# A change to a kernel

A Trainium2 kernel in raw Bass. Each change is traced through the code before it is run; then its result is given, and at the end why.

## The inputs

From the reference program:

~~~python
D_MODEL = 1024
BATCH = 1
SEQ = 512
DEPTH = 1
DEC_BATCH = 8
DEC_SEQ = 8
PAST_LEN = 4096
PAGE_SIZE = 128
N_HEADS = 8
HEAD_DIM = 64
D_ATTN = N_HEADS * HEAD_DIM
D_CONV = 512
CONV_W = 31
N_IDX_HEADS = 8
IDX_DIM = 32
TOPK_MAX = 256
D_FF = 2816
ROPE_THETA = 10000.0
EPS = 1e-6
Q_BLOCK = 128
IDX_W_SCALE = (N_IDX_HEADS * IDX_DIM) ** -0.5
SPLIT_SIZES = [D_CONV, D_CONV, D_ATTN, D_ATTN, D_ATTN, N_IDX_HEADS * IDX_DIM, IDX_DIM, N_IDX_HEADS, D_MODEL, D_MODEL]
P_IN = sum(SPLIT_SIZES)
SPLIT_AT = [int(i) for i in np.cumsum(SPLIT_SIZES)[:-1]]
kernel_name = "macaron_conv_dsa_hybrid_step"
_drawn_inputs = setup_inputs
def setup_inputs(seed: int = 0) -> dict:
    key = jax.random.key(seed)
    ks = jax.random.split(key, 32)
    n_pages = PAST_LEN // PAGE_SIZE
    n_phys = (DEC_BATCH * n_pages * 5) // 4
    def nrm(k, shape, scale):
        return jax.random.normal(k, shape, jnp.float32) * scale
    def gain(k, shape):
        return 1.0 + 0.05 * jax.random.normal(k, shape, jnp.float32)
    perm = jax.random.permutation(ks[6], n_phys)[:DEC_BATCH * n_pages]
    return {
        "x_prompt": nrm(ks[0], (BATCH, SEQ, D_MODEL), 1.0),
        "x_sample": nrm(ks[1], (DEC_BATCH, DEC_SEQ, D_MODEL), 1.0),
        "cache_k": nrm(ks[2], (DEPTH, n_phys, PAGE_SIZE, N_HEADS, HEAD_DIM), 1.0),
        "cache_v": nrm(ks[3], (DEPTH, n_phys, PAGE_SIZE, N_HEADS, HEAD_DIM), 1.0),
        "cache_idx_k": nrm(ks[4], (DEPTH, n_phys, PAGE_SIZE, IDX_DIM), 1.0),
        "state_conv": nrm(ks[5], (DEPTH, DEC_BATCH, CONV_W - 1, D_CONV), 0.5),
        "page_table": perm.reshape(DEC_BATCH, n_pages).astype(jnp.int32),
        "g_ffn1": gain(ks[7], (DEPTH, D_MODEL)),
        "w_ffn1_in": nrm(ks[8], (DEPTH, D_MODEL, 2 * D_FF), D_MODEL ** -0.5),
        "w_ffn1_out": nrm(ks[9], (DEPTH, D_FF, D_MODEL), D_FF ** -0.5),
        "g_mix": gain(ks[10], (DEPTH, D_MODEL)),
        "w_in": nrm(ks[11], (DEPTH, D_MODEL, P_IN), D_MODEL ** -0.5),
        "g_q": gain(ks[12], (DEPTH, HEAD_DIM)),
        "g_k": gain(ks[13], (DEPTH, HEAD_DIM)),
        "w_dw": nrm(ks[14], (DEPTH, CONV_W, D_CONV), CONV_W ** -0.5),
        "b_dw": nrm(ks[15], (DEPTH, D_CONV), 0.02),
        "g_cln": gain(ks[16], (DEPTH, D_CONV)),
        "b_cln": nrm(ks[17], (DEPTH, D_CONV), 0.02),
        "w_cout": nrm(ks[18], (DEPTH, D_CONV, D_MODEL), D_CONV ** -0.5),
        "w_aout": nrm(ks[19], (DEPTH, D_ATTN, D_MODEL), D_ATTN ** -0.5),
        "w_o": nrm(ks[20], (DEPTH, D_MODEL, D_MODEL), D_MODEL ** -0.5),
        "g_ffn2": gain(ks[21], (DEPTH, D_MODEL)),
        "w_ffn2_in": nrm(ks[22], (DEPTH, D_MODEL, 2 * D_FF), D_MODEL ** -0.5),
        "w_ffn2_out": nrm(ks[23], (DEPTH, D_FF, D_MODEL), D_FF ** -0.5),
    }
def setup_inputs(seed=0):
    import zlib
    import numpy as np
    out = dict(_drawn_inputs(seed))
    spreads = {}
    factors = {'g_q': 8.0, 'b_dw': 4.428, 'g_cln': 3.105, 'b_cln': 8.0, 'g_ffn2': 2.868}
    for name, (base, spread) in spreads.items():
        noise = np.random.default_rng([zlib.crc32(name.encode()), seed]).standard_normal(out[name].shape)
        drawn = base * np.exp(spread * noise) if base else spread * noise
        out[name] = __import__('jax').numpy.asarray(drawn.astype(out[name].dtype))
    for name, factor in factors.items():
        out[name] = (out[name] * factor).astype(out[name].dtype)
    return out
~~~

## The kernel

This version passes the check below. Parts that the changes do not touch are left out, as marked.

~~~python
from contextlib import ExitStack
import numpy as np
import concourse.bass as bass
from concourse import mybir
ALU = mybir.AluOpType
ACT = mybir.ActivationFunctionType
AX = mybir.AxisListType
F32 = mybir.dt.float32
F32R = mybir.dt.float32r
BF16 = mybir.dt.bfloat16
I32 = mybir.dt.int32
P = 128
D = 1024
SEQ, NSEQ, NEW = 512, 8, 8
NS = NSEQ * NEW
NT = NS + SEQ
HALF = NT // 2
KD = D // P
# ... lines 19 to 32 left out
EPS = 1e-6
# ... lines 34 to 48 left out
def constants():
# ... lines 50 to 75 left out
    slot = np.arange(P)
    c["jslot"] = np.stack([16 * (slot // 8) + 8 * h + slot % 8 for h in range(2)], axis=1).astype(np.float32)
# ... lines 78 to 85 left out
def hybrid_step(nc, inp, con, out):
    ctx = ExitStack()
    with ctx:
        base0 = 16512
        used = {}
        def place(off, items):
            res = []
            for name, shape, dt in items:
                size = int(np.prod(shape[1:])) * (2 if dt == BF16 else 4)
                size = (size + 31) // 32 * 32
                assert off + size <= 229344, (name, off, size)
                res.append(nc.alloc_sbuf_tensor_at(name, list(shape), dt, offset=off))
                used[name] = (off, size)
                off += size
            return res, off
        (xT, h_hi, h_lo, w_raw, w_hi, w_lo, rstd, ident, ones, g1c, gmc, g2c, causal, ptile), arena = place(base0, [
            ("xT", (P, KD, NT), F32), ("h_hi", (P, KD, NT), F32R), ("h_lo", (P, KD, NT), F32R),
            ("w_raw", (P, 2, 1024), F32), ("w_hi", (P, 2, 1024), F32R), ("w_lo", (P, 2, 1024), F32R),
            ("rstd", (P, NT), F32), ("ident", (P, P), F32), ("ones", (P, P), F32),
# ... lines 105 to 111 left out
        (a_hi, a_lo, silu_g, prod_t), _ = place(arena, [
            ("a_hi", (P, KF, NT), F32R), ("a_lo", (P, KF, NT), F32R), ("silu_g", (P, 2, NT), F32), ("prod_t", (P, 2, NT), F32)])
        (sq, hf, xnat), _ = place(arena, [("sq", (P, KD, NT), F32), ("hf", (P, 3, NT), F32), ("xnat", (P, TB, D), F32)])
        (vns, vnp, qTp, kTp, qTs, kTs, iT, wisc, S, attT, idxT), m1 = place(arena, [
            ("vns", (NS, DA), F32), ("vnp", (P, 4, DA), F32), ("qTp", (P, KA, SEQ), F32), ("kTp", (P, KA, SEQ), F32),
            ("qTs", (P, KA, NS), F32), ("kTs", (P, KA, NS), F32), ("iT", (P, 3, NT), F32),
            ("wisc", (P, TB, IH), F32), ("S", (P, WIDTH), F32), ("attT", (P, KA, NT), F32), ("idxT", (P, 2, NS), I32)])
        (ring,), _ = place(used["vnp"][0], [("ring", (P, RING, 1024), F32)])
        (a1h, silu1, prod1), e_ = place(used["vnp"][0], [("a1h", (P, 8, SEQ), F32R), ("silu1", (P, 2, SEQ), F32), ("prod1", (P, 2, SEQ), F32)])
        assert e_ <= used["qTs"][0]
        (a1l,), _ = place(m1, [("a1l", (P, 8, SEQ), F32R)])
        (xs, hTs, tmps), e_ = place(used["S"][0], [("xs", (NS, D), F32), ("hTs", (P, KD, NS), F32), ("tmps", (NS, 512), F32)])
        assert e_ <= used["attT"][0]
# ... lines 125 to 132 stand in the diff
        (U_p, yacc), _ = place(m1, [("U_p", (P, KC, CW - 1 + SEQ), F32), ("yacc", (P, KC, NT), F32)])
        (rp,), e_ = place(used["yacc"][0], [("rp", (P, 4, SEQ), F32)])
        (idxn,), _ = place(used["yacc"][0], [("idxn", (P, 4, NI), F32)])
        m2 = m1 + 4 * 2 * NT * 4
        assert e_ <= m2
        (kn,), _ = place(used["yacc"][0], [("kn", (P, 4, DA), F32)])
        (gate_a,), _ = place(used["h_hi"][0], [("gate_a", (P, 4, 2, NT), F32)])
        (wn,), _ = place(used["w_raw"][0], [("wn", (P, 6, 1024), F32)])
        (h32,), _ = place(used["h_lo"][0], [("h32", (P, KD, NT), F32)])
        (c_hi, c_lo), _ = place(used["h_lo"][0], [("c_hi", (P, KC, NT), F32R), ("c_lo", (P, KC, NT), F32R)])
# ... lines 143 to 150 left out
        (hns,), _ = place(used["a_s"][0], [("hns", (NS, D), F32)])
# ... lines 152 to 162 left out
        (ptb, ptf, dpt, cend, prl, pgs), e_ = place(lookups, [
            ("ptb", (P, NSEQ * NPAGE), I32), ("ptf", (P, NSEQ * NPAGE), F32), ("dpt", (P, NSEQ * NPAGE), F32),
            ("cend", (P, 16), F32), ("prl", (P, 2, P), F32), ("pgs", (P, 2, NS), F32)])
        assert e_ <= used["attT"][0] + used["attT"][1]
        (kv, G, qb, kprod, sgb, U_s, nlog), _ = place(m2, [
            ("kv", (P, KV, 2, DA), F32), ("G", (P, 16, NS), F32), ("qb", (P, 4, DA), F32), ("kprod", (P, 2, DA), F32),
            ("sgb", (P, 2, NT), F32), ("U_s", (P, KC, NSEQ, CW - 1 + NEW), F32), ("nlog", (NS, H, NS), F32)])
        (L, zq), e_ = place(used["qb"][0], [("L", (NS, H, TOPK_S + NS), F32), ("zq", (P, 4, 2, 56), F32)])
        assert e_ <= used["sgb"][0]
        (pT, pnT, mz), e_ = place(used["L"][0], [("pT", (P, 2, H, NS), F32), ("pnT", (NS, H, NS), F32), ("mz", (P, 2, DA), F32)])
        assert e_ <= used["zq"][0]
        (conv_mean, ysq), _ = place(used["sgb"][0], [("conv_mean", (P, NT), F32), ("ysq", (P, KC, NT), F32)])
        (stn, unat), e_ = place(used["attT"][0], [("stn", (120, 2, DC), F32), ("unat", (P, 2, DC), F32)])
        assert e_ <= used["attT"][0] + used["attT"][1]
        (bias_new, m8, headmask, qsel), e_ = place(used["S"][0], [
            ("bias_new", (P, 3, SEQ), F32), ("m8", (P, 8), F32), ("headmask", (P, DA), F32), ("qsel", (P, 16), F32)])
        assert e_ <= used["attT"][0]
        (ropetp, ropeip, iro), e_ = place(used["attT"][0], [
            ("ropetp", (P, TB, HD), F32), ("ropeip", (P, TB, ID), F32), ("iro", (P, 4, 12, ID), F32)])
        assert e_ <= used["attT"][0] + used["attT"][1]
        (pTp, gpack), e_ = place(used["iT"][0], [("pTp", (P, 2, 4, P), F32), ("gpack", (P, KC, NS), F32)])
        assert e_ <= used["wisc"][0]
        (Lp, Pp, mzb), e_ = place(used["h_lo"][0], [("Lp", (P, 2, SEQ), F32), ("Pp", (P, 4, SEQ), F32), ("mzb", (P, 2, DA), F32)])
        assert e_ <= used["w_raw"][0]
        (t_hi, t_lo), _ = place(used["vns"][0], [("t_hi", (P, KA, NT), F32R), ("t_lo", (P, KA, NT), F32R)])
        (m_hi, m_lo), _ = place(m2, [("m_hi", (P, KD, NT), F32R), ("m_lo", (P, KD, NT), F32R)])
        (gate_c,), e_ = place(used["kTp"][0], [("gate_c", (P, 4, 2, NT), F32)])
        assert e_ <= used["attT"][0]
        (ropet, ropei), _ = place(lookups, [("ropet", (P, TB, HD), F32), ("ropei", (P, TB, ID), F32)])
        ps = ctx.enter_context(nc.psum_tensor("ps", [P, 8, 512], F32))
        q_dram = nc.dram_tensor("q_scratch", (NS, DA), F32, kind="Internal").ap()
        wi_dram = nc.dram_tensor("wi_scratch", (NS, IH), F32, kind="Internal").ap()
        gate_dram = nc.dram_tensor("gate_scratch", (8, P, 2 * NT), F32, kind="Internal").ap()
        sems = {}
        def S_(name):
            if name not in sems:
                sems[name] = ctx.enter_context(nc.semaphore(name))
            return sems[name]
        block = ctx.enter_context(nc.Block())
        U_FFN = KD // 4 * 2 * (FF // 256) + 4 * 6
        U1, UA = 0, U_FFN
# ... lines 204 to 206 left out
        UM = UA
# ... lines 208 to 211 left out
        PAIR = ("ping_free", "pong_free")
# ... lines 213 to 215 left out
        def out_unit(t, cg):
            return U1 + 4 * THIRDS[t][1] + 8 * t + 2 * cg
        def usize(u):
            if (UA > u >= out_unit(2, 0) and u % 2):
                return 512
# ... lines 221 to 227 stand in the diff
        def keys_at(first, last):
            return [n for n in range(NS) if first <= KEYS[n] < last]
        def gather_after(n):
            if n < KV:
                return 0
            if n < NS:
                return KEYS[n - KV] + 2
            if n < NS + KV:
                return max(KEYS[n - KV] + 2, KEYS[NS - 1])
            return None
        def pair_ps(half, m):
            return ps[:, 4 * half + 2 * m:4 * half + 2 * m + 2, 0:HALF]
        def halves(ap):
            return ap.rearrange("p (h n) -> p h n", h=2)
        win_v = inp["w_in"].rearrange("o (k p) n -> p (o k) n", p=P)
        @block.sync
        def _(sp):
# ... lines 245 to 252 left out
            def load(u, src, slot, n):
                sp.wait_ge(S_("lo_ready"), u + 1)
                sp.sem_inc(S_("turns"), 1)
                dst = w_raw[:, slot, 0:n]
                sp.dma_start(dst.rearrange("p (k n) -> p k n", k=src.shape[1]), src).then_inc(S_(f"raw{slot}"), 16)
            def ffn(u0, w1, w2):
                v1 = w1.rearrange("o (k p) n -> p (o k) n", p=P)
                v2 = w2.rearrange("o (k p) n -> p (o k) n", p=P)
                with sp.Fori(0, FF // 256) as i:
                    for j in range(4):
                        load(u0 + 4 * i + j, v1[:, 4 * (j % 2):4 * (j % 2) + 4, bass.ds(i * 256 + (j // 2) * FF, 256)], j % 2, 1024)
                with sp.Fori(0, 2) as i:
                    for j in range(12):
                        k0 = 4 * (j % 6)
                        k1 = min(k0 + 4, KF)
                        load(u0 + 44 + 12 * i + j, v2[:, k0:k1, bass.ds(i * 512 + (j // 6) * 256, 256)], j % 2, (k1 - k0) * 256)
# ... lines 269 to 279 left out
            for kp in range(KF // 2):
                for hf_ in range(2):
                    stream(f2[:, 2 * kp:2 * kp + 2, 512 * hf_:512 * hf_ + 512])
# ... lines 283 to 297 left out
            for t, (i0, i1) in enumerate(THIRDS):
# ... lines 299 to 303 left out
                for cg in range(4):
                    for q in range(2):
                        k0 = 8 * t + 4 * q
# ... lines 307 to 309 left out
            def native_load(m, src, n):
                if m >= 6:
                    sp.wait_ge(S_("ring_used"), N_RING + m - 5)
                elif m in (1, 4):
                    sp.wait_ge(S_("lo_ready"), UA + (2 if m == 1 else 1))
                else:
                    sp.wait_ge(S_("unit_used"), UA + (1 if m in (0, 5) else 2))
# ... lines 317 to 321 left out
            for m in range(NB, NATIVE):
# ... lines 323 to 328 left out
                if n == 10:
                    sp.wait_ge(S_("qk_ready"), 3)
                    for b in range(4):
                        for key, src in (("k_", kn[:, b, :]), ("v_", vnp[:, b, :]), ("ik_", iro[:, b, 8, :])):
# ... lines 333 to 360 left out
        def _(pe):
# ... lines 362 to 366 left out
            def unit(u, slot, x_hi, x_lo, kc0, nk, half, first, last, between=None):
                pe.wait_ge(S_("lo_ready"), u + 3)
                hi = w_hi[:, slot, 0:nk * 256].rearrange("p (k n) -> p k n", k=nk)
                lo = w_lo[:, slot, 0:nk * 256].rearrange("p (k n) -> p k n", k=nk)
                for m in range(2):
                    if m and between:
                        between()
                    for k in range(nk):
                        for w, x, fst in ((hi, x_hi, True), (hi, x_lo, False), (lo, x_hi, False)):
                            for hf_ in range(2):
                                mm = pe.matmul(ps[:, 4 * half + 2 * m + hf_, 0:HALF], w[:, k, m * P:(m + 1) * P],
# ... lines 378 to 386 stand in the diff
                mm.then_inc(S_("sums_ready"), 1)
            def prompt_sums(n, bank, squares):
                for k in range(KD):
                    pe.wait_ge(S_("sq_ready"), KD * n + k + 1)
                    mm = pe.matmul(ps[:, bank, :], ones[:, :], squares[:, k, :], start=(k == 0), stop=(k == KD - 1))
                mm.then_inc(S_("sums_ready"), 1)
            n_ring = [0]
            def stream_mm(bank, nk, n, x, k0, first, last):
# ... lines 395 to 397 left out
                for k in range(nk):
                    r = NS * (k % 2)
                    mm = pe.matmul(ps[r:r + NS, bank, 0:n], x[:, k0 + k, :], wt[:, k, :], start=(first and k < 2), stop=(last and k >= nk - 2))
                mm.then_inc(S_("ring_used"), 1)
                n_ring[0] += 1
            def prompt_unit(u, x_hi, x_lo, c0, kc0, nk, half, first, last):
                pe.wait_ge(S_("lo_ready"), u + 3)
                hi = w_hi[:, u % 2, 0:nk * 256].rearrange("p (k n) -> p k n", k=nk)
                lo = w_lo[:, u % 2, 0:nk * 256].rearrange("p (k n) -> p k n", k=nk)
                for m in range(2):
                    for k in range(nk):
                        for w, x, fst in ((hi, x_hi, True), (hi, x_lo, False), (lo, x_hi, False)):
                            mm = pe.matmul(ps[:, 2 * half + m, :], w[:, k, m * P:(m + 1) * P], x[:, kc0 + k, c0:c0 + SEQ],
# ... lines 411 to 422 stand in the diff
                pe.wait_ge(S_("act_ready"), KF * (f + 1))
                with pe.Fori(0, 2) as i:
                    for j in range(12):
                        if j == 0:
                            pe.wait_ge(S_("ping_free"), i + (ping0 + 12))
                        if j == 6:
                            pe.wait_ge(S_("pong_free"), i + (pong0 + 12))
                        k0 = 4 * (j % 6)
                        unit(12 * i + (u0 + 44 + j), j % 2, a_hi, a_lo, k0, min(4, KF - k0), j // 6, j % 6 == 0, j % 6 == 5)
# ... lines 432 to 457 left out
            for t in range(6):
# ... lines 459 to 479 left out
                if t == 3:
                    pe.wait_ge(S_("ms_ready"), ROOT["prompt 1"])
# ... lines 482 to 574 left out
            def new_logits():
                pe.wait_ge(S_("qkT_evac"), 2)
                for r in (0, 64):
                    for h in range(r // 64, H, 2):
                        mm = pe.matmul(ps[0:NS, 4, h * NS:(h + 1) * NS], qTs[r:r + 64, h // 2, :], kTs[r:r + 64, h // 2, :], start=(h == 0), stop=True,
# ... lines 580 to 590 left out
            pe.wait_ge(S_("h_ready"), KD)
            taken = [0, 0]
            def open_pair(half):
                if taken[half]:
                    pe.wait_ge(S_(PAIR[half]), taken[half])
                taken[half] += 1
            for t, (i0, i1) in enumerate(THIRDS):
                for i in range(i0, i1):
                    for j in range(4):
                        if j % 2 == 0:
                            open_pair(j // 2)
                        prompt_unit(in_unit(i) + j, h_hi, h_lo, NS, 4 * (j % 2), 4, j // 2, j % 2 == 0, j % 2 == 1)
# ... lines 603 to 620 left out
                for cg in range(4):
                    open_pair(cg % 2)
                    for q in range(2):
                        k0 = 8 * t + 4 * q
                        pe.wait_ge(S_("act_ready"), min(k0 + 4, KF))
                        prompt_unit(out_unit(t, cg) + q, a1h, a1l, 0, 4 * q, min(4, KF - k0), cg % 2, q == 0, q == 1)
# ... lines 627 to 633 stand in the diff
                    pe.wait_ge(S_("nat_evac"), 4 + b + 1)
                    for j in range(3):
                        mm = pe.transpose(ps[:, 4 + b, j * P:(j + 1) * P], iro[:, b, 4 * j:4 * j + 4, :].rearrange("p a b -> p (a b)"), ident[:, :])
                    mm.then_inc(S_("iT_done"), 1)
            def prompt_dots(first, last):
                pe.wait_ge(S_("iT_evac"), 5)
# ... lines 640 to 647 left out
            pe.wait_ge(S_("pong_free"), taken[1])
# ... lines 649 to 785 left out
            def pvalue(i):
# ... lines 787 to 791 left out
                for kb in range(b + 1):
                    mm = pe.matmul(ps[r:r + 64, 6 + i // 2 % 2, 0:P], vnp[:, kb, h * HD:(h + 1) * HD], pTp[:, i % 2, kb, :],
                                   start=(kb == 0), stop=(kb == b))
                mm.then_inc(S_("patt_done"), 1)
            def conv_sums(st, x):
                for k in range(KC):
                    pe.wait_ge(S_("ln_in"), KC * st + k + 1)
                    for hf_ in range(2):
                        mm = pe.matmul(ps[:, hf_, 0:HALF], ones[:, :], x[:, k, hf_ * HALF:(hf_ + 1) * HALF], start=(k == 0), stop=(k == KC - 1))
                mm.then_inc(S_("sums_ready"), 1)
# ... lines 802 to 819 left out
            for v in range(KD):
# ... lines 821 to 823 left out
                if v == 1:
                    pe.wait_ge(S_("ms_ready"), ROOT["conv"])
# ... lines 826 to 828 left out
                unit(UM + v, v % 2, t_hi if v < 4 else c_hi, t_lo if v < 4 else c_lo, 0, 4, 1 - v % 2, True, True)
            pe.wait_ge(S_("merge_free"), KD + 1)
            pe.wait_ge(S_("m_ready"), 5)
            with pe.Fori(0, 2) as i:
                for half in range(2):
                    pe.wait_ge(S_("o_free"), 2 * i + (half + 1))
# ... lines 835 to 841 stand in the diff
                n = NS if tb == 0 else P
                c0 = 0 if tb == 0 else NS + P * (tb - 1)
                for g in range(2):
                    f = 2 * tb + g
                    if f >= 2:
                        pe.wait_ge(S_("y_ready"), f - 1)
                    for j in range(4):
                        mm = pe.transpose(ps[0:n, f % 2, j * P:(j + 1) * P], xT[:, 4 * g + j, c0:c0 + n], ident[:, :])
                    mm.then_inc(S_("y_done"), 1)
        @block.scalar
        def _(act):
            own = [0]
            def link(ins):
                own[0] += 1
                ins.then_inc(S_("act_own"), 1)
            def settle():
                act.wait_ge(S_("act_own"), own[0])
            def split_hi(u, slot, n=1024, k=None):
# ... lines 860 to 868 stand in the diff
                for k in range(KD):
                    act.wait_ge(S_("hf_ready"), KD * n + k + 1)
                    act.activation(h_hi[:, k, :], hf[:, k % 3, :], ACT.Copy).then_inc(S_("hhi_ready"), 1)
            def ffn(u0, ping0, f):
                with act.Fori(0, FF // 256) as i:
                    h0 = u0 // 2
                    split_hi(4 * i + (u0 + 1), 1, k=2 * i + h0)
                    split_hi(4 * i + (u0 + 2), 0, k=2 * i + (h0 + 1))
                    act.wait_ge(S_("unit_used"), 4 * i + (u0 + 4))
                    act.wait_ge(S_("prod_taken"), 2 * i + (22 * f + 1))
                    for m in range(2):
                        ins = act.activation(halves(silu_g[:, m, :]), pair_ps(0, m), ACT.Silu)
                        ins.then_inc(S_("silu_ready" if m == 0 else "ping_free"), 1)
                    split_hi(4 * i + (u0 + 3), 1, k=2 * i + (h0 + 1))
                    split_hi(4 * i + (u0 + 4), 0, k=2 * i + (h0 + 2))
                for i in range(2):
                    h0 = u0 // 2 + 22
                    for j in range(1, 13):
                        if i == 0 or j < 12:
                            split_hi(12 * i + (u0 + 44 + j), j % 2, n=512 if j % 6 == 5 else 1024, k=6 * i + (h0 + j // 2))
# ... lines 889 to 892 left out
            def hi(u):
                split_hi(u, u % 2, n=usize(u), k=u // 2)
            def sample_norm(n):
                act.activation(hns[:, :], xs[:, :], ACT.Square, accum_out=small[0:NS, 48:49]).then_inc(S_("ssq_ready"), 1)
                act.wait_ge(S_("ms_ready"), ROOT[f"sample {n + 1}"])
# ... lines 898 to 911 left out
            def prompt_norm(n, h_f):
                act.wait_ge(S_("ms_ready"), ROOT[f"prompt {n + 1}"])
                act.activation(rstd[:, NS:NT], rstd[:, NS:NT], ACT.Sqrt).then_inc(S_("root_ready"), 1)
                for k in range(KD):
                    act.wait_ge(S_("hf_ready"), KD * n + k + 1)
                    act.activation(h_hi[:, k, NS:NT], h_f(k), ACT.Copy).then_inc(S_("hhi_ready"), 1)
            act.wait_ge(S_("const_in"), 32)
            sample_norm(0)
            for f in range(8):
                act.wait_ge(S_("xt_done"), f + 1)
                act.activation(xT[:, 4 * (f % 2):4 * (f % 2) + 4, NS + P * (f // 2):NS + P * (f // 2 + 1)], ps[:, 6 + f % 2, :].rearrange("p (j n) -> p j n", j=4),
                               ACT.Copy).then_inc(S_("xt_evac"), 1)
            act.wait_ge(S_("xt_evac"), 8)
            for k in range(KD):
                act.activation(sqp[:, k, :], xT[:, k, NS:NT], ACT.Square).then_inc(S_("sq_ready"), 1)
# ... lines 927 to 944 left out
            act.activation(xT[:, :, 0:NS], ps[:, 6, :].rearrange("p (k n) -> p k n", k=KD), ACT.Copy).then_inc(S_("x1T_evac"), 1)
# ... lines 946 to 953 left out
            for t in range(8):
# ... lines 955 to 959 left out
                if t == 1:
                    act.wait_ge(S_("ms_ready"), ROOT["qk sample"])
                    act.activation(small[0:NS, 8:24], small[0:NS, 8:24], ACT.Sqrt).then_inc(S_("root_ready"), 1)
                if t == 2:
                    act.wait_ge(S_("h_ready"), KD)
                    hi(0)
                if t == 3:
                    hi(1)
            act.wait_ge(S_("scores_done"), 8)
            for n in (1, 3):
                act.activation(S[:, 0:PAST // 2].rearrange("p (g k f) -> p k g f", g=16, f=4)[:, :, :, n], ps[:, n, :].rearrange("p (k g) -> p k g", g=16), ACT.Copy)\
                    .then_inc(S_("S_half"), 1)
# ... lines 972 to 977 stand in the diff
                    if i:
                        hi(b + 1)
                    hi(b + 2)
                    act.wait_ge(S_("unit_used"), b + 4)
                    if i:
                        act.wait_ge(S_("prod_taken"), 2 * i + 1)
                    for m in range(2):
                        act.activation(silu1[:, m, :], ps[:, m, :], ACT.Silu).then_inc(S_("silu_ready" if m == 0 else "ping_free"), 1)
                    hi(b + 3)
# ... lines 987 to 996 stand in the diff
                for b in range(4):
                    act.wait_ge(S_("iT_done"), b + 3)
                    act.activation(iT[:, :, NS + P * b:NS + P * (b + 1)], ps[:, 4 + b, 0:3 * P].rearrange("p (j n) -> p j n", j=3), ACT.Copy)\
                        .then_inc(S_("iT_evac"), 1)
            def relu(first, last):
# ... lines 1002 to 1008 left out
            for g, (dst, n) in enumerate(((idxn, NI), (qn, DA), (kn, DA), (vnp, DA))):
# ... lines 1010 to 1020 left out
            def sigmoid(half):
                for m in range(2):
                    act.activation(halves(sgb[:, m, :]), pair_ps(half, m), ACT.Sigmoid).then_inc(S_("sgb_ready" if m == 0 else "mix_free"), 1)
# ... lines 1024 to 1030 left out
            for pr in range(2):
                act.wait_ge(S_("ring_used"), N_RING + NB + 4 * pr + 2)
                if pr == 1:
                    act.wait_ge(S_("u_ready"), 2)
                sigmoid(0)
            def qk_root(w):
                act.wait_ge(S_("ms_ready"), ROOT["qk"[w]])
# ... lines 1038 to 1121 left out
            for k in range(KC):
                act.wait_ge(S_("xc_ready"), k + 1)
                act.activation(ysq[:, k, :], yacc[:, k, :], ACT.Square).then_inc(S_("ln_in"), 1)
# ... lines 1125 to 1130 left out
            act.wait_ge(S_("ms_ready"), ROOT["conv"])
            act.activation(rstd[:, :], rstd[:, :], ACT.Sqrt).then_inc(S_("root_ready"), 1)
# ... lines 1133 to 1140 left out
            merge_hi(UM + 3)
            merge_hi(UM + 4)
            merge_hi(UM + 5)
            for v in range(4):
                merge_hi(UM + 6 + v)
# ... lines 1146 to 1155 stand in the diff
        def _(dve):
            own = [0]
            def link(ins):
                own[0] += 1
                ins.then_inc(S_("dve_own"), 1)
                return ins
            def settle():
                dve.wait_ge(S_("dve_own"), own[0])
            def lk(ins):
                link(ins)
                settle()
            def split_lo(u, slot, n=1024):
                dve.wait_ge(S_("hi_ready"), u + 1)
                dve.tensor_tensor(w_lo[:, slot, 0:n], w_raw[:, slot, 0:n], w_hi[:, slot, 0:n].bitcast(F32), ALU.subtract)\
                    .then_inc(S_("lo_ready"), 1)
            def norm(n, gain):
                dve.wait_ge(S_("sums_ready"), 5)
                dve.tensor_scalar(halves(rstd[:, :]), ps[:, 0:2, 0:HALF], 1.0 / D, EPS, ALU.mult, ALU.add).then_inc(S_("ms_ready"), 1)
                dve.wait_ge(S_("root_ready"), ROOT["all 3"])
                lk(dve.reciprocal(rstd[:, :], rstd[:, :]))
                def low(k):
                    dve.wait_ge(S_("hhi_ready"), KD + 1 + k + 1)
                    dve.tensor_tensor(h_lo[:, k, :], hf[:, k % 3, :], h_hi[:, k, :].bitcast(F32), ALU.subtract).then_inc(S_("h_ready"), 1)
                for k in range(KD):
                    if k >= 3:
                        dve.wait_ge(S_("h_ready"), KD + k - 2)
                    dve.scalar_tensor_tensor(out=hf[:, k % 3, :], in0=xT[:, k, :], scalar=gain[:, k:k + 1], in1=rstd[:, :], op0=ALU.mult, op1=ALU.mult)\
# ... lines 1183 to 1186 left out
                dve.wait_ge(S_("h_ready"), 2 * KD)
            def ffn(u0, f):
                with dve.Fori(0, FF // 256) as i:
                    for j in range(1, 5):
                        split_lo(4 * i + (u0 + j), j % 2)
                    dve.wait_ge(S_("unit_used"), 4 * i + (u0 + 6))
                    dve.wait_ge(S_("ping_free"), i + (C_FFN + 1))
                    for m in range(2):
                        dve.tensor_tensor(halves(prod_t[:, m, :]), halves(silu_g[:, m, :]), pair_ps(1, m), ALU.mult).then_inc(S_("prod_taken"), 1)
                    dve.wait_ge(S_("prod_taken"), 2 * i + (22 * f + 3))
                    dve.sem_inc(S_("pong_free"), 1)
# ... lines 1198 to 1205 left out
                for i in range(2):
                    for half in range(2):
                        for j in range(6 * half + 1, 6 * half + 7):
                            if i == 0 or j < 12:
                                split_lo(12 * i + (u0 + 44 + j), j % 2, n=512 if j % 6 == 5 else 1024)
                        dve.wait_ge(S_("unit_used"), 12 * i + (u0 + 44 + 6 * half + 5 + 3))
                        for m in range(2):
                            xm = halves(xT[:, 4 * i + 2 * half + m, :])
                            ins = dve.scalar_tensor_tensor(out=xm, in0=pair_ps(half, m), scalar=0.5, in1=xm, op0=ALU.mult, op1=ALU.add)
                            ins.then_inc(S_("x_updated" if m == 0 else ("ping_free" if half == 0 else "pong_free")), 1)
            dve.sem_inc(S_("lo_ready"), 2)
            dve.sem_inc(S_("unit_used"), 2)
            dve.sem_inc(S_("merge_free"), 2)
            dve.sem_inc(S_("o_free"), 2)
            for name in ("prod_taken", "logits_ready", "m_ready"):
                dve.sem_inc(S_(name), 1)
            dve.memset(ones[:, :], 1.0).then_inc(S_("ones_ready"), 1)
            def sample_norm(n, gain, bank):
                dve.wait_ge(S_("ssq_ready"), n + 1)
                dve.tensor_scalar(small[0:NS, 49:50], small[0:NS, 48:49], 1.0 / D, EPS, ALU.mult, ALU.add).then_inc(S_("ms_ready"), 1)
# ... lines 1226 to 1246 left out
            def prompt_norm(n, gain, bank, h_f):
                dve.wait_ge(S_("sums_ready"), n + 1)
                dve.tensor_scalar(rstd[:, NS:NT], ps[:, bank, :], 1.0 / D, EPS, ALU.mult, ALU.add).then_inc(S_("ms_ready"), 1)
                dve.wait_ge(S_("root_ready"), ROOT[f"prompt {n + 1}"])
                lk(dve.reciprocal(rstd[:, NS:NT], rstd[:, NS:NT]))
                def low(k):
                    dve.wait_ge(S_("hhi_ready"), KD * n + (n > 0) + k + 1)
                    dve.tensor_tensor(h_lo[:, k, NS:NT], h_f[:, k % 3, :], h_hi[:, k, NS:NT].bitcast(F32), ALU.subtract).then_inc(S_("h_ready"), 1)
                for k in range(KD):
                    if k >= 3:
                        dve.wait_ge(S_("h_ready"), KD * n + (n > 0) + k - 2)
# ... lines 1258 to 1262 left out
                dve.wait_ge(S_("h_ready"), KD * (n + 1) + (n > 0))
# ... lines 1264 to 1272 left out
            for hf_ in range(2):
                xh = xs[:, 512 * hf_:512 * hf_ + 512]
                dve.wait_ge(S_("ring_used"), n0 - 1 + hf_)
                lk(fold(tmps[:, :], hf_, 512))
                ins = dve.scalar_tensor_tensor(out=xh, in0=tmps[:, :], scalar=0.5, in1=xh, op0=ALU.mult, op1=ALU.add)
                if hf_ == 0:
                    lk(ins)
            ins.then_inc(S_("x1_ready"), 1)
# ... lines 1281 to 1335 left out
            qk_squares(qks[:, :, :].rearrange("p b (h d) -> p (b h) d", d=HD), rt1s[:, :, :, :].rearrange("p b h d -> p (b h) d"), msq, small[0:NS, 24:40])\
                .then_inc(S_("ms_ready"), 1)
# ... lines 1338 to 1362 left out
            def prod(i):
                c = 2 * (i % 4)
                dve.wait_ge(S_("unit_used"), in_unit(i) + 6)
                for m in range(2):
                    if m == 0:
                        dve.wait_ge(S_("silu_ready"), i + 1)
                    else:
                        dve.wait_ge(S_("ping_free"), i + 1 + 2 * (i // 4))
                    dve.tensor_tensor(prod1[:, m, :], silu1[:, m, :], ps[:, 2 + m, :], ALU.mult).then_inc(S_("prod_taken"), 1)
                dve.wait_ge(S_("prod_taken"), 2 * i + 3)
                dve.sem_inc(S_("pong_free"), 1)
# ... lines 1374 to 1381 left out
            def out_add(t, cg):
                dve.wait_ge(S_("unit_used"), out_unit(t, cg) + 4)
                for m in range(2):
                    xm = xT[:, 2 * cg + m, NS:NT]
                    ins = dve.scalar_tensor_tensor(out=xm, in0=ps[:, 2 * (cg % 2) + m, :], scalar=0.5, in1=xm, op0=ALU.mult, op1=ALU.add)
                    if m == 0:
                        link(ins)
                    else:
                        ins.then_inc(S_(PAIR[cg % 2]), 1)
            def u_part(pr, m):
# ... lines 1392 to 1397 left out
                dve.tensor_tensor(U_p[:, ch, CW - 1 + HALF - NS:CW - 1 + SEQ], sg[:, 1, :], a[:, 1, :], ALU.mult).then_inc(S_("u_ready"), 1)
            def u_pair(pr):
                dve.wait_ge(S_("sgb_ready"), pr + 1)
                dve.wait_ge(S_("mix_free"), pr + 1)
                dve.wait_ge(S_("ring_used"), N_RING + NB + 4 * pr + 4)
                for m in range(2):
                    u_part(pr, m)
                dve.wait_ge(S_("u_ready"), 2 * pr + 2)
# ... lines 1406 to 1495 left out
            def onehot(s):
                if s >= 2:
                    dve.wait_ge(S_("onehot_used"), s - 1)
                for d in range(16):
# ... lines 1500 to 1503 left out
                    link(dve.tensor_scalar(oa, a_in, float(d), None, ALU.is_equal))
                    ins = dve.tensor_scalar(ob_, b_in, float(d), pcol[:, 0:1], ALU.is_equal, ALU.mult)
                    if d < 15:
                        link(ins)
                    else:
                        settle()
                        ins.then_inc(S_("onehot_ready"), 1)
# ... lines 1511 to 1527 left out
            link(dve.tensor_scalar(nb[:, :], ps[0:NS, 7, 0:NS], -1.0, -OFF, ALU.add, ALU.mult))
            lk(dve.tensor_reduce(small[0:NS, 6:7], ps[0:NS, 7, 0:NS], AX.X, ALU.add))
            lk(dve.tensor_scalar(small[0:NS, 7:8], small[0:NS, 6:7], -1.0, float(TOPK_S), ALU.mult, ALU.add))
            link(dve.tensor_scalar(slotbias[:, :], slotno[:, :], small[0:NS, 7:8], OFF, ALU.is_ge, ALU.mult))
            settle()
# ... lines 1533 to 1539 left out
            for c in range(2):
                ins = dve.scalar_tensor_tensor(out=idxT[:, c, :].rearrange("p (s q) -> p s q", s=NSEQ), in0=pgs[:, c, :].rearrange("p (s q) -> p s q", s=NSEQ),
                                               scalar=float(PAGE), in1=row[:, :, c, :], op0=ALU.mult, op1=ALU.add)
                if c == 0:
                    link(ins)
                else:
                    ins.then_inc(S_("idxT_ready"), 1)
# ... lines 1547 to 1550 left out
                dve.wait_ge(S_("logits_ready"), n + 1)
                dve.tensor_tensor(kprod[:, :, :], kv[:, n % KV, :, :], qb[:, j, :].unsqueeze(1).to_broadcast([P, 2, DA]), ALU.mult)\
                    .then_inc(S_("kv_used"), 1)
                dve.wait_ge(S_("kv_used"), n + 1)
                dve.tensor_reduce(G[:, :, n],
                                  kprod[:, :, :].rearrange("p c (h d) -> p (c h) d", h=H), AX.X, ALU.add).then_inc(S_("logits_ready"), 1)
# ... lines 1557 to 1562 stand in the diff
            for v in range(in_unit(10) - 1, UA):
                if v + 2 < UA:
                    split_lo(v + 2, v % 2, usize(v + 2))
                if v == in_unit(10) - 1:
# ... lines 1567 to 1572 stand in the diff
            dve.wait_ge(S_("ping_free"), 17)
            dve.wait_ge(S_("pong_free"), 17)
            settle()
            dve.wait_ge(S_("sums_ready"), 2)
            dve.tensor_scalar(rstd[:, NS:NT], ps[:, 0, :], 1.0 / D, EPS, ALU.mult, ALU.add).then_inc(S_("ms_ready"), 1)
            dve.wait_ge(S_("root_ready"), ROOT["prompt 2"])
            lk(dve.reciprocal(rstd[:, NS:NT], rstd[:, NS:NT]))
            for k in range(KD):
                dve.scalar_tensor_tensor(out=h32[:, k, NS:NT], in0=xT[:, k, NS:NT], scalar=gmc[:, k:k + 1], in1=rstd[:, NS:NT], op0=ALU.mult, op1=ALU.mult)\
                    .then_inc(S_("hf_ready"), 1)
            dve.wait_ge(S_("hf_ready"), 2 * KD)
            keys(UA, UA + 4)
# ... lines 1585 to 1590 left out
            settle()
            keys(UA + 4, UA + 8)
            during = keys_at(UA + 8, UA + 12)
            n = 0
            for b in range(1, 4):
                nk = P * (b + 1)
                Sb = bias_new[:, b - 1, :]
                for h in range(IH):
                    dve.wait_ge(S_("prelu_ready"), n + 1)
                    w = wisc[:, b + 1, h:h + 1]
                    settle()
# ... lines 1602 to 1612 left out
                link(dve.tensor_tensor(Sb[:, P * b:nk], Sb[:, P * b:nk], causal[:, :], ALU.add))
            def choose(b):
                nk = P * (b + 1)
                Sb = bias_new[:, b - 1, 0:nk]
                settle()
# ... lines 1618 to 1620 left out
                link(dve.tensor_scalar(Sb, Sb, 2 * BARRED, OFF, ALU.is_ge, ALU.mult))
            msq = small[:, 8:8 + 4 * H]
            def prompt_qk(w):
# ... lines 1624 to 1626 left out
                qk_squares(v, rt1[:, :, :, :].rearrange("p b h d -> p (b h) d"), msq, rt2[:, 0, 0:1, :].rearrange("p a b -> p (a b)"))\
                    .then_inc(S_("ms_ready"), 1)
# ... lines 1629 to 1704 left out
            dve.wait_ge(S_("sums_ready"), 3)
            mu = conv_mean[:, :]
            lk(dve.tensor_scalar(halves(mu), ps[:, 0:2, 0:HALF], 1.0 / DC, None, ALU.mult))
# ... lines 1708 to 1716 left out
            dve.wait_ge(S_("sums_ready"), 4)
            dve.tensor_scalar(halves(rstd[:, :]), ps[:, 0:2, 0:HALF], 1.0 / DC, EPS, ALU.mult, ALU.add).then_inc(S_("ms_ready"), 1)
            dve.wait_ge(S_("ms_ready"), ROOT["conv"])
            dve.wait_ge(S_("root_ready"), ROOT["conv"])
            lk(dve.reciprocal(rstd[:, :], rstd[:, :]))
            dve.wait_ge(S_("xc_ready"), KC)
            for k in range(KC):
                dve.scalar_tensor_tensor(out=yacc[:, k, :], in0=yacc[:, k, :], scalar=gcln[:, k:k + 1], in1=rstd[:, :], op0=ALU.mult, op1=ALU.mult)\
                    .then_inc(S_("xc_ready"), 1)
            def gate(v):
# ... lines 1727 to 1729 left out
                dve.wait_ge(S_("unit_used"), UM + v + 3)
                for m in range(2):
                    ins = dve.tensor_tensor(halves(g[:, m, :]), halves(g[:, m, :]), pair_ps(1 - v % 2, m), ALU.mult)
                    if m == 0:
                        link(ins)
                    else:
                        ins.then_inc(S_("merge_free"), 1)
                if v >= 4:
                    dve.wait_ge(S_("merge_free"), v + 3)
                    settle()
# ... lines 1740 to 1748 left out
                dve.tensor_tensor(c_lo[:, k, :], yacc[:, k, :], c_hi[:, k, :].bitcast(F32), ALU.subtract).then_inc(S_("c_ready"), 1)
                if k == 1:
                    gate(1)
            for v in range(2, KD):
                gate(v)
            dve.wait_ge(S_("lo_ready"), UO + 3)
# ... lines 1755 to 1760 stand in the diff
                    ins = dve.tensor_tensor(xm, xm, pair_ps(1 - pr % 2, m), ALU.add)
                    ins.then_inc(S_("x_updated" if m == 0 else "o_free"), 1)
            norm(2, g2c)
            ffn(U2, 1)
            for f in range(2 * TB):
# ... lines 1766 to 1769 left out
        def _(pool):
            def split_lo(u, slot, n):
                pool.wait_ge(S_("hi_ready"), u + 1)
                pool.tensor_tensor(w_lo[:, slot, 0:n], w_raw[:, slot, 0:n], w_hi[:, slot, 0:n].bitcast(F32), ALU.subtract)\
                    .then_inc(S_("lo_ready"), 1)
# ... lines 1775 to 1796 left out
            def lo(u):
                split_lo(u, u % 2, usize(u))
            lo(0)
            lo(1)
# ... lines 1801 to 1850 left out
            pool.wait_ge(S_("lo_ready"), UM + 2)
# ... lines 1852 to 1886 left out
~~~

## The check

Each version is built for the chip and then run in the instruction-level simulator with its race detector on. The run must end, and the outputs must be finite and agree with the reference within bounds. A version can fail by a data race, a semaphore race, a deadlock, NaN or inf, wrong values, a read of memory that it has not written, or a refusal by the build. The simulator fills memory that was never written with NaN and refuses most reads of bytes that still belong to an earlier tile. The race detector takes semaphore waits and drains, with what follows from them, as order. Queue order serves between TensorE's matmuls and transposes, except in the row-tile case below; on another engine it does not order a compute instruction's write after an earlier compute instruction's read, whatever the distance. It also counts as data races, when nothing orders them, two engines on one PSUM bank and 32-partition quadrant, reads included; two matmuls from different row tiles of one tiling mode into one bank and quadrant; and two Pool instructions in which different Q7 cores both read or both write the same 16 partitions, the cores being counted from each operand's start partition. A wait on an engine's compute instruction covers its earlier compute instructions. Most reads of SBUF or PSUM bytes last written under another tensor's name are refused, padding included.

## Change 1, to the kernel above

~~~diff
--- before.py
+++ after.py
@@ -125,8 +125,8 @@
         (xnp,), _ = place(used["h_hi"][0], [("xnp", (P, 4, D), F32)])
         (sqp,), _ = place(used["h_lo"][0], [("sqp", (P, KD, SEQ), F32)])
         (hfp,), _ = place(used["w_hi"][0], [("hfp", (P, 3, SEQ), F32)])
-        (sq1,), e_ = place(used["vnp"][0], [("sq1", (P, KD, SEQ), F32)])
-        assert e_ <= used["qTs"][0]
+        (sq1,), e_ = place(used["h_hi"][0], [("sq1", (P, KD, SEQ), F32)])
+        assert e_ <= used["h_lo"][0]
         (idxs, iros, qks, rt1s, rt2s), _ = place(m1, [
             ("idxs", (NS, 1, NI), F32), ("iros", (NS, 1, 12, ID), F32), ("qks", (NS, 2, DA), F32),
             ("rt1s", (NS, 2, H, 32), F32), ("rt2s", (NS, 2, H, 32), F32)])
@@ -221,7 +221,7 @@
             return 1024
         def value_token(n):
             return 16 * (n // 16) + 4 * (n % 4) + n % 16 // 4
-        KEYS = [v for v, c in ((57, 1), (58, 2), (60, 2), (61, 1), (62, 2), (63, 1), (64, 2), (65, 1), (66, 2), (67, 3)) for n in range(c)]
+        KEYS = [v for v, c in ((57, 1), (58, 2), (60, 2), (61, 1), (62, 2), (63, 1), (64, 2), (65, 1), (66, 2), (UA, 3)) for n in range(c)]
         KEYS += [UA + n for n in range(4)] + [UA + 4 + n * 2 // 5 for n in range(10)] + [UA + 9 + n // 2 for n in range(6)]
         KEYS += [UA + 12 + n * 2 // 5 for n in range(10)]
         KEYS += [UA + 16 + n // 4 for n in range(NS - len(KEYS))]
@@ -378,9 +378,11 @@
                                                x[:, kc0 + k, hf_ * HALF:(hf_ + 1) * HALF],
                                                start=(first and k == 0 and fst), stop=(last and k == nk - 1 and w is lo))
                 mm.then_inc(S_("unit_used"), 1)
-            def norm_sums(n):
-                for k in range(KD):
-                    pe.wait_ge(S_("sq_ready"), KD * n + k + 1)
+            def norm_sums():
+                pe.wait_ge(S_("squares_added"), 2)
+                for k in (0, KD - 2, KD - 1):
+                    if k:
+                        pe.wait_ge(S_("sq_ready"), 2 * KD + k + 1)
                     for hf_ in range(2):
                         mm = pe.matmul(ps[:, hf_, 0:HALF], ones[:, :], sq[:, k, hf_ * HALF:(hf_ + 1) * HALF],
                                        start=(k == 0), stop=(k == KD - 1))
@@ -411,12 +413,25 @@
                                            start=(first and k == 0 and fst), stop=(last and k == nk - 1 and w is lo))
                 mm.then_inc(S_("unit_used"), 1)
             def ffn(f, u0, ping0, pong0, hbase):
-                pe.wait_ge(S_("h_ready"), hbase + 4)
+                def rows_unit(u, slot, kc0):
+                    pe.wait_ge(S_("lo_ready"), u + 3)
+                    hi = w_hi[:, slot, :].rearrange("p (k n) -> p k n", k=4)
+                    lo = w_lo[:, slot, :].rearrange("p (k n) -> p k n", k=4)
+                    for k in range(4):
+                        pe.wait_ge(S_("h_ready"), hbase + kc0 + k + 1)
+                        for m in range(2):
+                            for w, x, fst in ((hi, h_hi, True), (hi, h_lo, False), (lo, h_hi, False)):
+                                for hf_ in range(2):
+                                    mm = pe.matmul(ps[:, 2 * m + hf_, 0:HALF], w[:, k, m * P:(m + 1) * P],
+                                                   x[:, kc0 + k, hf_ * HALF:(hf_ + 1) * HALF],
+                                                   start=(kc0 + k == 0 and fst), stop=(kc0 + k == KD - 1 and w is lo))
+                    mm.then_inc(S_("unit_used"), 1)
                 with pe.Fori(0, FF // 256) as i:
                     pe.wait_ge(S_("ping_free"), i + (ping0 + 1))
                     for j in range(4):
-                        if j == 1:
-                            pe.wait_ge(S_("h_ready"), hbase + KD)
+                        if j < 2:
+                            rows_unit(4 * i + (u0 + j), j, 4 * j)
+                            continue
                         if j == 2:
                             pe.wait_ge(S_("pong_free"), i + (pong0 + 1))
                         unit(4 * i + (u0 + j), j % 2, h_hi, h_lo, 4 * (j % 2), 4, j // 2, j % 2 == 0, j % 2 == 1)
@@ -627,7 +642,12 @@
                     if t == 1:
                         onehots(3 + cg)
             pe.wait_ge(S_("ping_free"), taken[0])
-            prompt_sums(1, 0, sq1)
+            pe.wait_ge(S_("squares_added"), 1)
+            for k in (0, KD - 2, KD - 1):
+                if k:
+                    pe.wait_ge(S_("sq_ready"), KD + k + 1)
+                mm = pe.matmul(ps[:, 0, :], ones[:, :], sq1[:, k, :], start=(k == 0), stop=(k == KD - 1))
+            mm.then_inc(S_("sums_ready"), 1)
             def turn_index():
                 pe.wait_ge(S_("iro_ready"), 2)
                 for b in range(4):
@@ -835,7 +855,7 @@
                     unit(4 * i + (UO + 2 * half), 0, m_hi, m_lo, 0, 4, 1 - half, True, False)
                     pe.wait_ge(S_("m_ready"), KD + 1)
                     unit(4 * i + (UO + 2 * half + 1), 1, m_hi, m_lo, 4, 4, 1 - half, False, True)
-            norm_sums(2)
+            norm_sums()
             ffn(1, U2, C_FFN - 1, C_FFN - 1, KD)
             pe.wait_ge(S_("pong_free"), C_FFN + 13)
             for tb in range(TB):
@@ -860,9 +880,6 @@
                 act.wait_ge(S_(f"raw{slot}"), 16 * (k + 1))
                 act.wait_ge(S_("unit_used"), u + 1)
                 act.activation(w_hi[:, slot, 0:n], w_raw[:, slot, 0:n], ACT.Copy).then_inc(S_("hi_ready"), 1)
-            def squares(n):
-                for k in range(KD):
-                    act.activation(sq[:, k, :], xT[:, k, :], ACT.Square).then_inc(S_("sq_ready"), 1)
             def root(n):
                 act.wait_ge(S_("ms_ready"), ROOT["all 3"])
                 act.activation(rstd[:, :], rstd[:, :], ACT.Sqrt).then_inc(S_("root_ready"), 1)
@@ -972,6 +989,10 @@
             act.wait_ge(S_("qkT_done"), 1)
             act.activation(qTs[:, :, :], ps[:, 4, 0:KA * NS].rearrange("p (j n) -> p j n", j=KA), ACT.Copy).then_inc(S_("qkT_evac"), 1)
             act.activation(kTs[:, :, :], ps[:, 4, KA * NS:2 * KA * NS].rearrange("p (j n) -> p j n", j=KA), ACT.Copy).then_inc(S_("qkT_evac"), 1)
+            def prompt_squares(cg):
+                act.wait_ge(S_(PAIR[cg % 2]), 16 + cg // 2)
+                for k in (2 * cg, 2 * cg + 1):
+                    act.activation(sq1[:, k, :], xT[:, k, NS:NT], ACT.Square).then_inc(S_("sq_ready"), 1)
             for t, (i0, i1) in enumerate(THIRDS):
                 for i in range(i0, i1):
                     b = in_unit(i)
@@ -987,10 +1008,11 @@
                     hi(b + 4)
                 for n in range(1, 9 if t < 2 else 8):
                     hi(out_unit(t, 0) + n)
-            act.wait_ge(S_("ping_free"), 17)
-            act.wait_ge(S_("pong_free"), 17)
-            for k in range(KD):
-                act.activation(sq1[:, k, :], xT[:, k, NS:NT], ACT.Square).then_inc(S_("sq_ready"), 1)
+                    if t == 2 and n % 2 == 1:
+                        cg = n // 2 - 1
+                        if cg >= 0:
+                            prompt_squares(cg)
+            prompt_squares(3)
             act.wait_ge(S_("ms_ready"), ROOT["prompt 2"])
             act.activation(rstd[:, NS:NT], rstd[:, NS:NT], ACT.Sqrt).then_inc(S_("root_ready"), 1)
             def evac_i():
@@ -1146,10 +1168,18 @@
                 for m in range(2):
                     act.wait_ge(S_("merge_step"), 2 * v + m + 1)
                     act.activation(m_hi[:, 2 * v + m, :], gate_c[:, v, m, :], ACT.Copy).then_inc(S_("mhi_ready"), 1)
+            def squares(k):
+                act.activation(sq[:, k, :], xT[:, k, :], ACT.Square).then_inc(S_("sq_ready"), 1)
             for j in range(2, 9):
                 split_hi(UO + j, j % 2, k=(UO + j) // 2)
+                if j in (3, 5, 7):
+                    act.wait_ge(S_("o_free"), 2 + j // 2)
+                    squares(j - 3)
+                    squares(j - 2)
+            act.wait_ge(S_("x_updated"), 4)
+            squares(KD - 2)
             act.wait_ge(S_("o_free"), 2 + 4)
-            squares(2)
+            squares(KD - 1)
             root(2)
             ffn(U2, C_FFN, 1)
         @block.vector
@@ -1557,6 +1587,16 @@
             def keys(first, last):
                 for n in keys_at(first, last):
                     key_logits(n)
+            def add_squares(s, base, k0):
+                dve.wait_ge(S_("sq_ready"), base + k0 + 2)
+                settle()
+                if k0:
+                    lk(dve.tensor_tensor(s[:, 0, :], s[:, 0, :], s[:, k0, :], ALU.add))
+                ins = dve.tensor_tensor(s[:, 0, :], s[:, 0, :], s[:, k0 + 1, :], ALU.add)
+                if k0 == 4:
+                    ins.then_inc(S_("squares_added"), 1)
+                else:
+                    link(ins)
             settle()
             dve.wait_ge(S_("lo_ready"), in_unit(10) + 2)
             split_lo(in_unit(10), 0)
@@ -1567,6 +1607,9 @@
                     prod(9)
                 if v == in_unit(10) + 3:
                     prod(10)
+                cg = (v - out_unit(2, 0)) // 2
+                if v > out_unit(2, 1) - 1 and v % 2 == 0:
+                    add_squares(sq1, KD, 2 * cg - 2)
                 if v > in_unit(10) + 3 and v % 2:
                     out_add(2, (v - out_unit(2, 0)) // 2)
                 keys(v, v + 1)
@@ -1755,6 +1798,8 @@
             for pr in range(4):
                 for j in (1, 2):
                     split_lo(UO + 2 * pr + j, j % 2)
+                if pr:
+                    add_squares(sq, 2 * KD, 2 * pr - 2)
                 dve.wait_ge(S_("unit_used"), UO + 2 * pr + 4)
                 for m in range(2):
                     xm = halves(xT[:, 2 * pr + m, :])
~~~

### Trace

1. Hunks in order.
 - `sq1` moves from `vnp` to `h_hi`, with the assert against `h_lo`.
 - `KEYS`: the three entries at 67 become `UA`.
 - PE `norm_sums()`: waits `squares_added` ≥ 2, then uses k = 0, 6, 7 of `sq` into banks 0 and 1.
 - PE `ffn`: `rows_unit` replaces `unit` for j = 0, 1, with `h_ready` waits per k inside the `Fori`.
 - PE prompt sums: `squares_added` ≥ 1, k = 0, 6, 7 of `sq1` into bank 0.
 - ACT: `squares(n)` removed; `prompt_squares(cg)` added, interleaved with `hi`; the merge tail interleaves `squares(k)` with `split_hi`.
 - DVE: `add_squares`, called in the third third's loop and in the output-projection loop.

2. Space. `sq1` takes 8·512·4 = 16384 bytes; `h_hi` takes 8·576·4 = 18432 bytes. It ends before `h_lo`, so the assert holds. `F32` over the bytes of an `F32R` tensor under another name is served by writing before reading.

3. Who still reads `h_hi` when `sq1` is written? The prompt FFN's in-units read `h_hi` columns NS..NT, the last in `in_unit(10)+3`. `prompt_squares(0)` waits `PAIR[0]` = `ping_free` ≥ 16. With 11 in-units and 4 out column groups per third, ping opens are 11 + 2·3 = 17, consistent with the old final wait of 17. `ping_free` 16 is therefore the out_add of cg 0 in third 2 (15 increments after the in-units and two thirds, then cg 0 → 16, cg 2 → 17). That out_add waits `unit_used` ≥ `out_unit(2,0)+4`, past `in_unit(10)+3`, so the PE reads of `h_hi` are finished. The same count holds for pong: `pong_free` 16 is cg 1, 17 is cg 3. `prompt_squares` 0..3 wait 16, 16, 17, 17 on ping, pong, ping, pong. This matches 16 + cg // 2.

4. Does the `out_add` cover both rows' `xT`? m = 0 is `link`ed, m = 1 carries the PAIR increment, both on DVE. A wait on an engine's compute instruction covers its earlier compute instructions, so `xT` rows 2cg and 2cg+1 are ordered before the squares.

5. Who else holds `h_hi` bytes then? `xnp` was read early by the transposes. `gate_a` sits at `h_hi` too, and `h_hi` columns are rewritten by a later split for w_in. Its writers follow the norm, whose root waits `ms_ready`, after `sums_ready` 2, after the PE reads of `sq1`. But `sq1` rows 0, 6 and 7, read by PE, are last; k = 1..5 are read by DVE before `squares_added`. The native part uses `h32` at `h_lo`, not `h_hi`. `h32` samples are in `h_lo`, so no clash with `sq1`. `gate_a` loads or writes come from sigmoid evacuations after `ring_used`, after the PE's turn. Later accesses are thus ordered through `sums_ready`.

6. The moved read of `vnp` bytes: `sq1` formerly overlaid `a1h`; now the bytes hold `a1h` until native values, with fewer constraints. The native DMA loads use `wn` at `w_raw`; `vnp` is written by ACT after `nat` results. The old squares waited on `ping_free` and `pong_free` 17; the removed ACT waits are replaced by `prompt_squares(2)` (ping 17) and `prompt_squares(3)` (pong 17), so what follows on ACT keeps both.

7. ACT interleave in third 2: `for n in range(1, 8)`, with `hi(out_unit(2,0)+n)`; n = 1 gives cg −1, skipped; n = 3 → cg 0; n = 5 → cg 1; n = 7 → cg 2; then cg 3 after. Is there a deadlock at n = 3? With B = `out_unit(2,0)` the ACT has issued hi(B+1..B+3), then waits ping 16, needing out_add(2,0): `unit_used` ≥ B+4, which is unit B+1 done given the offset of 2. Unit B+1 needs `lo_ready` ≥ B+4, which is lo(B+1). ACT has given hi(B+3), so this is satisfiable. At n = 5, hi up to B+5, and cg 1 needs unit B+3. At n = 7, hi up to B+7, and cg 2 needs B+5. Last, cg 3 needs B+7. All are supplied.

8. DVE side: v runs from `in_unit(10)−1` to UA−1. `in_unit(10)+4` = B, and UA = B+8. At v = B+1: split_lo(B+3), out_add(2, 0). `add_squares` fires for v > `out_unit(2,1)−1` = B+1 and v even. Is B even? `usize` treats odd u as the short last half, and slots use u % 2; B = U1 + 4·11 + 16 = 60. v = 62: cg = 1, add k0 = 0, wait `sq_ready` ≥ KD+2, which needs `prompt_squares(0)`, which needs out_add cg 0 at v = 61. At v = 62, split_lo(64) first: hi(64) = n = 4 comes after squares(0) on ACT, fine. v = 64: k0 = 2, needs squares(1) after out_add at v = 63; split_lo(66) needs hi(66), n = 6, after squares(1). v = 66: k0 = 4, squares(2) needs out_add cg 2 at v = 65; v+2 = 68 = UA, no split. v = 67: out_add cg 3. So three adds, the last at v = 66 with `squares_added`.

9. Does `sq_ready` start at KD? The earlier `prompt_sums` passes n = 0 with `sq_ready` up to KD, then `KD + k + 1` was the old wait for n = 1. Base KD agrees, and 2·KD for the last norm. Values: k0 = 0 → 10, 2 → 12, 4 → 14.

10. `add_squares` hazards. k0 = 0: `sq1[0] += sq1[1]`, linked. k0 = 2: `settle()`, `sq1[0] += sq1[2]`, `lk` settles, then `+= sq1[3]`, linked. k0 = 4: the same, the last increments `squares_added` rather than `link`. `own` stays consistent. The PE reads `sq1[0]` after `squares_added`; k = 6, 7 under waits `KD+7` and `KD+8`. Sum: 0..5 in row 0, plus 6 and 7. start at k = 0, stop at k = 7. Correct.

11. Is `link` inside `Fori` a concern? These loops are Python `range`, so `own` counts are static. `settle` elsewhere is unaffected.

12. Bank 0 for the prompt sums: the PE waits `ping_free` ≥ `taken[0]` = 17, so cg 2's evacuation of banks 0 and 1 is done.

13. `KEYS`: the three 67s become UA = 68, called by `keys(UA, UA+4)` after the norm's `hf_ready` wait. `gather_after(n)` gives `KEYS[n−KV]+2`, which is one higher for these entries. Could Pool's gather hang? The Pool gathers lie in left-out lines, and no printed line calls `gather_after`. Before, 67+2 = 69; now 70, the value the following `UA+0` entries already gave. The list stays sorted: 66, 66, UA×3, UA. The order of `kv_used` stays by n. The key logits need Pool gathers and `qb`, without dependence on the prompt norm.

14. Could later-moved keys starve something in the ring of KV? `keys(UA, UA+4)` now handles 3 + 4 = 7 tokens in a row. Four plus three tokens stay short of the ten that one later call takes. `KV` and the Pool lines are left out, so that goes no further.

15. `rows_unit`: with `hbase` = KD, k = 0 waits `h_ready` 9 and k = 7 waits 16, the counts that `low(k)` raises in order up to 2·KD. Banks are 2m+hf_ = 0..3, one group each: start at kc0+k = 0 with the `hi`·`h_hi` product, stop at k = 7 with `w is lo`. One `unit_used` per unit. On later trips the waits are already met. Interleaving k across four banks is four separate zero regions, so no `first_mm` clears another group.

16. Bytes of `sq` in the merge tail. `sq` is 18432 bytes from `arena`; `t_hi` and `t_lo` are 9216 each from the same start, and `vns`+`vnp`+`qTp` = 2048+8192+8192 = 18432, so `gate_c` at `kTp` starts exactly after. `t_hi` is read by units UM..UM+3, finished before unit UO+1, which precedes `o_free` 3. No overlap with live data.

17. ACT in the merge tail: `o_free` starts at 2. j = 3, 5, 7 wait 3, 4, 5, so pr = 0, 1, 2 have updated rows 0..5. `x_updated` ≥ 4 covers row 6 if only the pr loop has raised it by then; `o_free` ≥ 6 covers row 7. For a hang: at j = 3 ACT has issued hi(UO+3); pr = 0 needs lo(UO+2) and unit UO+1. At pr = 1, `split_lo(UO+4)` needs hi(UO+4), issued after squares 0 and 1. The chain advances the same way to pr = 3.

18. PSUM under `norm_sums()`. Which banks does the last output pair use? PE at i = 1, half = 1 calls `unit(..., 1 - half, ...)`, so half 0: banks 0 to 3. DVE at pr = 3 reads `pair_ps(1 - pr % 2, m)` = `pair_ps(0, m)`: m = 0 is banks 0 and 1.

19. `norm_sums` writes `ps[:, hf_, 0:HALF]`, the same banks 0 and 1. Its first matmul (k = 0, start) now waits only `squares_added` ≥ 2. That increment comes from `add_squares(sq, 2 * KD, 4)` at pr = 3, placed before `dve.wait_ge(S_("unit_used"), UO + 2 * pr + 4)` and before the additions that read banks 0 and 1. In the old text k = 0 waited `sq_ready` 17, raised by `squares(2)` after `o_free` ≥ 6, which followed those reads. That order was removed.

20. Does anything else hold PE? Between the `Fori` and `norm_sums()` no line stands, and only k ≥ 6 waits on `sq_ready`. `sq_ready` 23 does follow row 6, but the k = 0 matmuls precede it. So PE, right after unit UO+7, overwrites banks 0 and 1 while DVE waits for that unit and then reads them. The Trainium skill's PSUM page states that TensorE write and VectorE read in one bank and quadrant are not arbitrated and must be guarded by semaphore.

21. Weighing: the prompt half is guarded by `ping_free` ≥ 17 and has no matching hole. The hole in the second norm is unordered on every schedule. Wrong `xT` rows 6 would follow, but the detector meets the unordered PSUM access first. Forecast: a data race on banks 0 and 1 between the k = 0 sums and the pr = 3 addition.

Verdict before the run: it fails with a data race (chance of passing: 4 in 100).

### Result

The version failed with a data race.

~~~text
PsumBankConflict: PSUM bank conflict (core 0): DVE READ(ps) and the earlier PE WRITE(ps) both use PSUM bank 0, partitions 0-31, and nothing orders them: the earlier instruction is PE instruction #4091 and engine DVE is only synchronized with PE instructions through #4090.
Prior Instruction I-5721 :  PE Matmult wait:S[squares_added]>=2 out=[dt.float32@ps_set:[[4096, 128], [1, 288]]] in=[dt.float32@sq_83_set:[[4608, 128], [1, 288]], dt.float32@ones_57_set:[[128, 128], [1, 128]]] start_tensor_calc=True stop_tensor_calc=False tile_size=(128, 128) tile_position=(0, 0) 
Current Instruction I-10466 : DVE TensorTensor wait:S[unit_used]>=86 out=[dt.float32@xT_49_set+3456:[[4608, 128], [1, 576]]] in=[dt.float32@xT_49_set+3456:[[4608, 128], [1, 576]], dt.float32@ps_set:[[4096, 128], [512, 2], [1, 288]]] op=AluOpType.add  update:S[x_updated]++1
~~~

## Trying a fix

Steps 18 to 20 found this fault. PE #4091, waiting only `squares_added` ≥ 2, writes bank 0; the DVE addition waiting `unit_used` ≥ 86 reads it. A repair can put `norm_sums()` behind that addition; `o_free` ≥ 6 does so and leaves every early square in place.

~~~diff
--- before.py
+++ after.py
@@ -380,4 +380,5 @@
                 mm.then_inc(S_("unit_used"), 1)
             def norm_sums():
+                pe.wait_ge(S_("o_free"), 6)
                 pe.wait_ge(S_("squares_added"), 2)
                 for k in (0, KD - 2, KD - 1):
~~~

`o_free` starts at 2 and gains one per output pair, so 6 follows both additions of pr = 3 and their reads of banks 0 to 3. Of PE, those additions and what stands before them on DVE need nothing later than unit UO+7, which PE has already issued, so no cycle arises. The prompt sums have `ping_free` for the same purpose. What remains is a fault hidden behind this one, in the overlap of `sq` or in the `h_ready` waits of `rows_unit`; neither shows one on paper. Chance of passing: 88 in 100.

The patched version passed the check.

The pass confirms that `o_free` ≥ 6 orders the sums behind the pr = 3 reads of `ps`; the patched version was not run on a chip. The patch cures the fault. It orders slightly more than bank 0 and 1 need, since it also awaits the m = 1 addition on banks 2 and 3, and gives up overlap of the k = 0 and k = 6 sums with it. The early squares and `add_squares` stay.

## Why change 1 failed

The deciding rule is on the Trainium skill's PSUM page: the hardware does not arbitrate a TensorE write against a VectorE read in one bank and quadrant. Before the change the k = 0 sums waited `sq_ready` 17, which ACT raised only after `o_free` ≥ 6, hence after the reads. A chip is harmed too: the `start` matmul can replace the output sums before they are added (not run).

The trace in hindsight. The forecast was right, and steps 18 to 20 decided it. The "later split for w_in" of step 5 has no printed line behind it: the prompt part forms `h32` instead, and `norm` counts `h_ready` on from KD. Steps 5, 6 and 13 rested partly on left-out lines for the writers of `gate_a` and `vnp` and for the Pool gathers. Since the patched version keeps the moved `sq1`, the changed `KEYS` and `rows_unit`, its pass settles in the simulator what steps 5, 6, 13 and 14 left open, and the condition on `x_updated` in step 17, though no run tested those hunks alone. The trace named no second fault, and the run of the patched version showed none.

To carry over. When a reduction's first matmul is released by an earlier semaphore than before, list which PSUM banks the old wait protected and check that every earlier access to them by another engine is still ordered before that matmul, by the new wait or by another one. An increment that its engine raises before its last read of the bank does not cover that read.
